# Trunk of feed-forward, hybrid recurrent and attention phases with residual norms

A Trainium2 kernel in raw Bass, and a series of changes to it. Each change is traced through the code, then its result is given.

The kernel runs six phases, four feed-forward, one hybrid and one attention, over a residual `h` of eight 128-row tiles kept in SBUF. Weights stream through a ring of four slots: the sync engine loads `raw`, the scalar engine, and for two hybrid blocks the vector engine, rounds it into `whi`, the vector engine forms the remainder `wlo`, and the tensor engine multiplies both parts into PSUM banks. Blocks are numbered across all phases, and `s_raw`, `s_whi`, `s_wlo` and `s_blk` order each slot's reuse. The vector engine adds each finished sum into `h` and raises `s_h`; `residual_hi` and `residual_lo` then build the next phase's weighted input `xn`. A phase returns the work of its last tiles as `before`, and the next phase issues those callbacks among its first weight conversions.

## The inputs

The reference program's inputs, by name, type and shape:

~~~text
x: float32 [1, 256, 1024]
norm_ff1: float32 [2, 1024]
ffn1_gate: float32 [2, 1024, 2816]
ffn1_up: float32 [2, 1024, 2816]
ffn1_down: float32 [2, 2816, 1024]
norm_mix: float32 [2, 1024]
norm_ff2: float32 [2, 1024]
ffn2_gate: float32 [2, 1024, 2816]
ffn2_up: float32 [2, 1024, 2816]
ffn2_down: float32 [2, 2816, 1024]
hyb_w_in: float32 [1, 1024, 4624]
ssd_conv_w: float32 [1, 4, 1536]
ssd_conv_b: float32 [1, 1536]
ssd_dt_bias: float32 [1, 16]
ssd_a_log: float32 [1, 16]
ssd_d: float32 [1, 16]
ssd_norm: float32 [1, 1024]
lru_conv_w: float32 [1, 4, 1024]
lru_conv_b: float32 [1, 1024]
lru_w_ra: float32 [1, 16, 64, 64]
lru_b_ra: float32 [1, 1024]
lru_w_ix: float32 [1, 16, 64, 64]
lru_b_ix: float32 [1, 1024]
lru_lambda: float32 [1, 1024]
hyb_w_out: float32 [1, 2048, 1024]
dif_w_qkv: float32 [1, 1024, 3072]
dif_lq1: float32 [1, 64]
dif_lk1: float32 [1, 64]
dif_lq2: float32 [1, 64]
dif_lk2: float32 [1, 64]
dif_subln: float32 [1, 128]
dif_w_o: float32 [1, 1024, 1024]
final_norm: float32 [1024]
~~~

## The kernel

This version passes the check below. Parts that the changes do not touch are left out, as marked.

~~~python
import math
from contextlib import ExitStack
import numpy as np
import concourse.bass as bass
from concourse import mybir
P = 128
D, T, FF = 1024, 256, 2816
DT, FT = D // P, FF // P
TC = T // P
F32, F32R, BF16 = mybir.dt.float32, mybir.dt.float32r, mybir.dt.bfloat16
ALU, ACT, AX = mybir.AluOpType, mybir.ActivationFunctionType, mybir.AxisListType.X
EPS = 1e-6
RING = 4
WARM = 11
KD = FT // 2
SLOT = KD * P
XBC, LW = 1536, 1024
NX, NL = XBC // P, LW // P
HEADS, HD = 16, 64
AH = 8
COL_Z, COL_XBC, COL_DT = 0, 1024, 2560
COL_GATE, COL_XB = 2576, 3600
LAMBDA_INIT = 0.8 - 0.6 * math.exp(-0.3 * 1)
MASKED = -3.0e38
SQRT_UP = 2.0 ** 40
PHASES = [("ffn", 0), ("hyb", 0), ("ffn", 1), ("ffn", 2), ("att", 0), ("ffn", 3)]
PAIRS = {"ffn": FT + DT, "hyb": 18 + DT, "att": 12 + DT // 2}
# ... lines 28 to 33 left out
NVEC = _at
# ... lines 35 to 38 left out
NCON = _at
def norm_weight(phases, n):
    if n == len(phases):
        return VEC["final_norm"]
# ... lines 43 to 46 left out
def trunk(nc, a, out, phases=PHASES):
    ctx = ExitStack()
    with ctx:
        def sb(name, shape, dt=F32):
            return ctx.enter_context(nc.sbuf_tensor(name, shape, dt))
        def sem(name):
            return ctx.enter_context(nc.semaphore(name))
# ... lines 54 to 69 left out
        cs_rows = nc.dram_tensor("cs_rows", (HEADS, T), F32, kind="Internal").ap()
        psum = ctx.enter_context(nc.psum_tensor("psum", [P, 8, 512], F32))
        banks = [psum[:, i, :] for i in range(8)]
        scores_ps = psum[:, 5:7, :]
        def cst(name):
            lo_, hi_ = CON[name]
            return con[:, lo_:hi_]
        ones = cst("ones")
        s_vec = sem("s_vec")
        s_ones = sem("s_ones")
        s_const = sem("s_const")
        s_x = [sem(f"s_x{i}") for i in range(4)]
        s_eps = sem("s_eps")
        s_raw = [sem(f"s_raw{i}") for i in range(RING)]
        s_whi = sem("s_whi")
        s_wlo = sem("s_wlo")
        s_blk = sem("s_blk")
        s_h = sem("s_h")
        s_hr = sem("s_hr")
        s_xhi = sem("s_xhi")
        s_xlo = sem("s_xlo")
        s_sq = sem("s_sq")
        s_acc = sem("s_acc")
        s_table = sem("s_table")
        s_warm = sem("s_warm")
        s_xsq = sem("s_xsq")
        s_xadd = sem("s_xadd")
        s_stat = sem("s_stat")
        s_rms = sem("s_rms")
        s_rb = sem("s_rb")
        s_gu = sem("s_gu")
        s_cor = sem("s_cor")
        s_gn = sem("s_gn")
        s_silu = sem("s_silu")
        s_hu = sem("s_hu")
        s_hhi = sem("s_hhi")
        s_hlo = sem("s_hlo")
        s_fw = sem("s_fw")
        s_fin = sem("s_fin")
        s_out = sem("s_out")
        first = [0]
        for kind, _ in phases:
            first.append(first[-1] + PAIRS[kind])
        def hidden_before(n):
            return FT * sum(1 for kind, _ in phases[:n] if kind == "ffn")
# ... lines 115 to 120 left out
        def tile_of(buf, s, k):
            return buf[:, s, 0:k * P].rearrange("p (k m) -> p k m", k=k)
        def load(sp, b, s, src, k, ring_full=True):
            if ring_full and not (isinstance(b, int) and b < RING):
                sp.wait_ge(s_wlo, b - RING + 1)
            sp.dma_start(tile_of(raw, s, k), src).then_inc(s_raw[s], 16)
        def load_x(sp, i):
            tiles = slice(2 * i, 2 * i + 2)
            sp.dma_start(h[:, tiles, :], a["xT"].rearrange("(d p) t -> p d t", p=P)[:, tiles, :]).then_inc(s_x[i], 16)
        def split_hi(act, b, s, k, turn, ring_full=True):
            if ring_full and not (isinstance(b, int) and b < RING):
                act.wait_ge(s_blk, b - RING + 1)
            act.wait_ge(s_raw[s], turn * 16 + 16)
            act.activation(whi[:, s, 0:k * P], raw[:, s, 0:k * P], ACT.Copy).then_inc(s_whi, 1)
        def split_lo(dve, b, s, k):
            dve.wait_ge(s_whi, b + 1)
            dve.tensor_tensor(wlo[:, s, 0:k * P], raw[:, s, 0:k * P], whi[:, s, 0:k * P].bitcast(F32),
                              ALU.subtract).then_inc(s_wlo, 1)
        def multiply(pe, b, s, k, x, k0, acc, start=True, stop=True, need=None, part=None):
            hi, lo = tile_of(whi, s, k), tile_of(wlo, s, k)
            pe.wait_ge(s_whi, b + 1)
            for j in part or range(k):
                t = k0 + j
                if need:
                    need(t)
                pe.matmul(acc, hi[:, j, :], x[:, t, 0, :], start=start and j == 0, stop=False)
                pe.matmul(acc, hi[:, j, :], x[:, t, 1, :], start=False, stop=False)
            pe.wait_ge(s_wlo, b + 1)
            for j in part or range(k):
                mm = pe.matmul(acc, lo[:, j, :], x[:, k0 + j, 0, :], start=False, stop=stop and j == k - 1)
            if j == k - 1:
                mm.then_inc(s_blk, 1)
        def multiply_wide(pe, b, s, k, x, k0, acc, start=True, stop=True, need=None):
            hi, lo = tile_of(whi, s, k), tile_of(wlo, s, k)
            pe.wait_ge(s_whi, b + 1)
            for j in range(k):
                t = k0 + j
                if need:
                    need(t)
                pe.matmul(acc, hi[:, j, :], x[:, t, :, :], start=start and j == 0, stop=False)
            pe.wait_ge(s_wlo, b + 1)
            for j in range(k):
                mm = pe.matmul(acc[:, T:2 * T], lo[:, j, :], x[:, k0 + j, 0, :], start=False,
                               stop=stop and j == k - 1)
            mm.then_inc(s_blk, 1)
        def wide(g, m):
            return banks[(2 + m, m)[g]]
        def wide_parts(g):
            pair = psum[:, 2:4, :] if g == 0 else psum[:, 0:2, :]
            return pair[:, :, 0:T], pair[:, :, T:2 * T]
        def half(pair, m):
            return banks[pair % 2][:, m * T:(m + 1) * T]
        def both(pair):
            return banks[pair % 2][:, :].rearrange("p (g t) -> p g t", g=2)
        def convert_hi(act, pair, k, ring_full=True, blocks=2):
            for b in (2 * pair, 2 * pair + 1)[:blocks]:
                split_hi(act, b, b % RING, k, b // RING, ring_full)
        def convert_lo(dve, pair, k, hi_of_second=False, between=lambda: None):
            b = 2 * pair
            split_lo(dve, b, b % RING, k)
            between()
            b += 1
            if hi_of_second:
                s = b % RING
                dve.wait_ge(s_blk, b - RING + 1)
                dve.wait_ge(s_raw[s], b // RING * 16 + 16)
                dve.tensor_copy(whi[:, s, 0:k * P], raw[:, s, 0:k * P]).then_inc(s_whi, 1)
            split_lo(dve, b, b % RING, k)
        def read_out(eng, pair):
            if pair < 0:
                return
            n = max(m for m in range(len(phases)) if first[m] <= pair)
            kind, j = phases[n][0], pair - first[n]
            inner = {"ffn": FT, "hyb": 18, "att": 12}[kind]
            if j >= inner:
                eng.wait_ge(s_h, DT * n + (j - inner + 1) * (2 if kind == "att" else 1))
            elif kind == "ffn":
                eng.wait_ge(s_gu, hidden_before(n) + j + 1)
            elif kind == "hyb":
# ... lines 200 to 204 left out
        def fresh(eng, n, d):
            if n == 0:
                eng.wait_ge(s_x[d // 2], 16)
            else:
                eng.wait_ge(s_h, DT * (n - 1) + d + 1)
        def residual_hi(act, n, d):
            fresh(act, n, d)
            w = norm_weight(phases, n) + d
            if n == len(phases):
                act.activation(fin[:, d, :], h[:, d, :], ACT.Copy, scale=vec[:, w:w + 1]).then_inc(s_fw, 1)
                return
            act.activation(xn[:, d, 0, :], h[:, d, :], ACT.Copy, scale=vec[:, w:w + 1]).then_inc(s_xhi, 1)
        def residual_lo(dve, n, d):
            if n == len(phases):
                return
            if n:
                dve.wait_ge(s_h, DT * (n - 1) + d + 1)
            dve.wait_ge(s_xhi, DT * n + d + 1)
            w = norm_weight(phases, n) + d
            dve.scalar_tensor_tensor(xn[:, d, 1, :], h[:, d, :], vec[:, w:w + 1],
                                     xn[:, d, 0, :].bitcast(F32), ALU.mult, ALU.subtract).then_inc(s_xlo, 1)
        xsq = arena[:, 4096:4096 + DT * T].rearrange("p (d t) -> p d t", d=DT)
        def input_squares(act, d):
            act.activation(xsq[:, d:d + 2, :], h[:, d:d + 2, :], ACT.Square).then_inc(s_xsq, 1)
        def input_sums(dve):
            dve.wait_ge(s_xsq, DT // 2)
            dve.tensor_tensor(xsq[:, 0:4, :], xsq[:, 0:4, :], xsq[:, 4:8, :], ALU.add).then_inc(s_xadd, 1)
            dve.wait_ge(s_xadd, 1)
            dve.tensor_tensor(xsq[:, 0:2, :], xsq[:, 0:2, :], xsq[:, 2:4, :], ALU.add).then_inc(s_xadd, 1)
            dve.wait_ge(s_xadd, 2)
            dve.tensor_tensor(sumsq[:], xsq[:, 0, :], xsq[:, 1, :], ALU.add).then_inc(s_xadd, 1)
        def squares_before(n):
            return n - 1
# ... lines 238 to 249 left out
        def sums_bank(n):
            wide_phase = n == len(phases) or phases[n][0] == "ffn"
            return banks[4 if wide_phase else 2][:, 0:T]
        def token_sums(pe, n):
# ... lines 254 to 263 left out
            if end:
                pe.wait_ge(s_sq, (DT - 1) * (squares_before(n) + 1))
                mm = pe.matmul(sums_bank(n), ones, sq[:], start=False, stop=True)
            mm.then_inc(s_stat, 1)
        def token_rms(act, n):
            act.wait_ge(s_stat, n + 1)
            if n:
                act.wait_ge(s_rb, n)
            act.activation(rms[:], sums_bank(n), ACT.Sqrt, scale=1.0 / D, bias=eps[:, 0:1]).then_inc(s_rms, 1)
        def token_scale(dve, n):
            dve.wait_ge(s_rms, n + 1)
            dve.reciprocal(rb[:], rms[:]).then_inc(s_rb, 1)
            dve.wait_ge(s_rb, n + 1)
        def add_residual(dve, n, d, acc, scale):
            dve.wait_ge(s_acc, DT * squares_before(n) + d + 1)
            dve.scalar_tensor_tensor(h[:, d, :], acc, scale, h[:, d, :], ALU.mult, ALU.add).then_inc(s_h, 1)
        def ffn_matrices(i):
            pre = "ffn1" if i % 2 == 0 else "ffn2"
            return [a[f"{pre}_{m}"][i // 2] for m in ("gate", "up", "down")]
# ... lines 283 to 285 left out
            def gate_up(it, ring_full):
                for s in range(RING):
                    c = it * (2 * P) + (s // 2) * P
                    load(sp, it * RING + (b0 + s), s,
                         (gate, up)[s % 2][:, bass.ds(c, P)].rearrange("(k p) m -> p k m", p=P), DT, ring_full)
# ... lines 291 to 303 left out
        def ffn_tensor(pe, n, i):
            p0, p1, hb = first[n], first[n] + FT, hidden_before(n)
            def gate_up(p, g, need=None, before_up=lambda: None):
                for m in range(2):
                    if m == 1:
                        before_up()
                    multiply_wide(pe, p * 2 + m, 2 * g + m, DT, xn, 0, wide(g, m), need=need if m == 0 else None)
            def down(p, g, need=None):
                for m in range(2):
                    multiply_wide(pe, p * 2 + m, 2 * g + m, KD, hid, m * KD, wide(0, g), start=m == 0, stop=m == 1,
                                  need=need)
# ... lines 315 to 330 left out
        def ffn_scalar(act, n, i, before):
            p0, t0, hb = first[n], 2 * first[n] // RING, hidden_before(n)
            def corrections(p, g):
                act.wait_ge(s_blk, p * 2 + 2)
                act.activation(cor[:, g, :, :], wide_parts(g)[1], ACT.Copy).then_inc(s_cor, 1)
            def silu(q, g):
                act.wait_ge(s_gn, q + 1)
                act.activation(act_g[:, g, :], gu[:, g, 0, :], ACT.Silu).then_inc(s_silu, 1)
            def hidden_hi(q, g, j):
                act.wait_ge(s_hu, q + 1)
                act.activation(hid[:, bass.ds(j, 1), 0, :].rearrange("p a t -> p (a t)"), hu[:, g, :],
                               ACT.Copy).then_inc(s_hhi, 1)
# ... lines 343 to 351 left out
                        input_squares(act, d)
                else:
                    convert_hi(act, p0 + g, DT, n > 0)
            token_rms(act, n)
            for it in range(1, FT // 2):
                for g in range(2):
                    for m in range(2):
                        split_hi(act, it * 4 + (2 * p0 + 2 * g + m), 2 * g + m, DT, it + t0)
                        if m == 0:
                            corrections(it * 2 + (p0 - 2 + g), g)
                    silu(it * 2 + (hb - 2 + g), g)
                    hidden_hi(it * 2 + (hb - 2 + g), g, it * 2 + (g - 2))
            for e in range(DT):
                if e < 2:
                    corrections(p0 + FT - 2 + e, e)
                    silu(hb + FT - 2 + e, e)
                    hidden_hi(hb + FT - 2 + e, e, FT - 2 + e)
                else:
                    residual_hi(act, n + 1, e - 2)
                convert_hi(act, p0 + FT + e, KD)
            return [lambda: residual_hi(act, n + 1, DT - 2), lambda: residual_hi(act, n + 1, DT - 1)]
        def ffn_vector(dve, n, i, before):
            p0, hb = first[n], hidden_before(n)
            def merge(p, q, g, early=False):
                dve.wait_ge(s_blk, p * 2 + 2)
                if not early:
                    dve.wait_ge(s_hlo, q - 1)
                dve.wait_ge(s_cor, q + 1)
                dve.tensor_tensor(gu[:, g, :, :], wide_parts(g)[0], cor[:, g, :, :], ALU.add).then_inc(s_gu, 1)
            def normalize(q, g):
                dve.wait_ge(s_gu, q + 1)
                dve.tensor_tensor(gu[:, g, :, :], gu[:, g, :, :], rb2, ALU.mult).then_inc(s_gn, 1)
            def product(q, g):
                dve.wait_ge(s_gn, q + 1)
                dve.wait_ge(s_silu, q + 1)
                dve.tensor_tensor(hu[:, g, :], act_g[:, g, :], gu[:, g, 1, :], ALU.mult).then_inc(s_hu, 1)
            def hidden_lo(q, g, j):
                dve.wait_ge(s_hhi, q + 1)
                v = hid[:, bass.ds(j, 1), :, :].rearrange("p a b t -> p (a b) t")
                dve.tensor_tensor(v[:, 1, :], hu[:, g, :], v[:, 0, :].bitcast(F32), ALU.subtract).then_inc(s_hlo, 1)
            def step(it, g, early=False):
                q = it * 2 + (hb - 2 + g)
                split_lo(dve, it * 4 + (2 * p0 + 2 * g), 2 * g, DT)
                merge(it * 2 + (p0 - 2 + g), q, g, early)
                normalize(q, g)
                split_lo(dve, it * 4 + (2 * p0 + 2 * g + 1), 2 * g + 1, DT)
                product(q, g)
                hidden_lo(q, g, it * 2 + (g - 2))
            for g in range(2):
                before[g]()
                if p0 + g == 0:
                    for d in range(1, DT):
                        residual_lo(dve, 0, d)
                    split_lo(dve, 0, 0, DT)
                    split_lo(dve, 1, 1, DT)
                    input_sums(dve)
                else:
                    convert_lo(dve, p0 + g, DT)
            token_scale(dve, n)
            if n == 0:
                for g in range(2):
                    step(1, g, True)
            with dve.Fori(2 if n == 0 else 1, FT // 2) as it:
                for g in range(2):
                    step(it, g)
            for e in range(DT):
                if e < 2:
                    q = hb + FT - 2 + e
                    merge(p0 + FT - 2 + e, q, e)
                    normalize(q, e)
                    product(q, e)
                    hidden_lo(q, e, FT - 2 + e)
                else:
                    down_out(dve, n, e - 2)
                convert_lo(dve, p0 + FT + e, KD)
            return [lambda: down_out(dve, n, DT - 2), lambda: down_out(dve, n, DT - 1)]
        def down_out(dve, n, d):
            p = first[n] + FT + d
            dve.wait_ge(s_blk, 2 * p + 2)
            if n:
                dve.wait_ge(s_acc, DT * squares_before(n) + d + 1)
            acc = wide(0, d % 2)
            dve.scalar_tensor_tensor(h[:, d, :], acc[:, T:2 * T], 0.5, h[:, d, :], ALU.mult, ALU.add).then_inc(s_hr, 1)
            dve.wait_ge(s_hr, hidden_before(n) // FT * DT + d + 1)
            dve.scalar_tensor_tensor(h[:, d, :], acc[:, 0:T], 0.5, h[:, d, :], ALU.mult, ALU.add).then_inc(s_h, 1)
            residual_lo(dve, n + 1, d)
        s_hw = sem("s_hw")
# ... lines 439 to 485 left out
        def grid(at, n, width=T):
            return arena[:, at:at + n * width].rearrange("p (n t) -> p n t", n=n)
# ... lines 488 to 503 left out
        X_, E_, U_, L_, D_, M_, DTR, DTA, NCS, ECS = row[:10]
        tok = small[:, 0:80]
        lam8 = small[:, 80:88]
        lt = [small[:, 88 + 8 * k:96 + 8 * k] for k in range(6)]
        arms = small[:, 136:138]
        yrms = small[:, 150:154].rearrange("p (g c) -> p g c", g=2)
        yrb = small[:, 154:158].rearrange("p (g c) -> p g c", g=2)
        ident, tri = cst("ident"), cst("tri")
        def seg_pair(m):
            return seg if m % 2 == 0 else seg_z if m < 4 else seg_p
        def seg_of(hd):
            return seg_pair(hd // 2)[:, hd % 2, :]
        def gate_of(k):
            return xbc[:, 8 + 2 * k:10 + 2 * k, :] if k < 2 else sz[:, 2 * k - 4:2 * k - 2, :]
        def lx(t):
            return xbc[:, 8 + t, :] if t < 4 else lx_hi[:, t - 4, :]
        CONV = [8, 9, 10, 11, 0, 1, 2, 3, 4, 5, 6, 7]
        ROUNDED_BY_VECTOR = (15, 16)
        OUT_BLOCKS = [(0, 0), (1, 0), (0, 1), (1, 1)] + [(d, q) for d in range(2, DT) for q in range(2)]
        def column(name, c):
            return vec[:, VEC[name] + c:VEC[name] + c + 1]
        CB_BANK = (6, 2)
        def conv_tile(ct):
            if ct < NX:
                return xbc[:, CONV[ct], :], "ssd_conv", NX, CONV[ct]
            return lx(ct - NX), "lru_conv", NL, ct - NX
        def hyb_weights(pool):
            pool.memset(arena[:, 7168:9216], 0.0).then_inc(s_zero, 1)
            pool.wait_ge(s_zero, 1)
            for g, name in enumerate(("lru_w_ra", "lru_w_ix")):
                w = a[name][0].rearrange("(t q) i j -> q i t j", q=2)
                for q in range(2):
                    pool.dma_start(lrw[64 * q:64 * q + 64, :, g, 64 * q:64 * q + 64], w[q]).then_inc(s_hw, 16)
            pool.dma_start(wdt, a["hyb_w_in"][0][:, COL_DT:COL_DT + HEADS].rearrange("(k p) m -> p k m", p=P)
                           ).then_inc(s_hw, 16)
        def hyb_sync(sp, n, i):
            b = 2 * first[n]
# ... lines 541 to 558 left out
        def hyb_tensor(pe, n, i):
            p0 = first[n]
            def dt_product():
                pe.wait_ge(s_wdt, 1)
                for k in range(DT):
                    mm = pe.matmul(banks[3][0:HEADS, 0:T], wdt[:, k, :], h[:, k, :], start=k == 0, stop=k == DT - 1)
                mm.then_inc(s_dtp, 1)
            def rows_to_tokens():
                pe.wait_ge(s_cs, 1)
                for k, r in enumerate((DTR[:, 0:P], DTR[:, P:T], NCS[:, 0:P], NCS[:, P:T], ECS[:, 0:P])):
                    mm = pe.transpose(banks[3][:, 16 * k:16 * k + 16], r, ident[0:HEADS, 0:HEADS])
                mm.then_inc(s_tokp, 1)
            def c_dot_b():
                pe.wait_ge(s_xc, 4)
                pe.wait_ge(s_rms, n + 1)
                for g in range(2):
                    bm, cm, out_ = xbc[:, 8 + g, :], xbc[:, 10 + g, :], banks[CB_BANK[g]]
                    pe.matmul(out_[:, 0:T], bm[:, 0:P], cm, start=True, stop=True)
                    pe.matmul(out_[:, T:T + P], bm[:, P:T], cm[:, P:T], start=True, stop=True).then_inc(s_cbp, 1)
            def x_to_tokens(g):
                pe.wait_ge(s_xc, 6 + 2 * g)
# ... lines 580 to 583 left out
                for c in range(TC):
                    for m in range(2):
                        mm = pe.transpose(banks[(4, 2)[g % 2]][:, (2 * c + m) * P:(2 * c + m + 1) * P],
                                          xbc[:, 2 * g + m, c * P:(c + 1) * P], ident)
                mm.then_inc(s_xtp, 1)
            def head_y(hd):
                t, q = hd // 2, hd % 2
# ... lines 591 to 597 left out
                pe.matmul(o[:, P:T], xtok[:, 1, HD * hd:HD * hd + HD], v[:, T:3 * P], start=False,
                          stop=True).then_inc(s_y, 1)
            def lru_gates(t):
                if t == 0:
# ... lines 602 to 608 left out
                pe.matmul(o[:, 0:T], lrw[:, t, 0, :], lx(t), start=True, stop=True)
                pe.matmul(o[:, T:2 * T], lrw[:, t, 1, :], lx(t), start=True, stop=True).then_inc(s_gp, 1)
            def group_sums(g):
                pe.wait_ge(s_ysq, 2 * g + 2)
                if g:
                    pe.wait_ge(s_gs, 2 * NL)
                for c in range(TC):
                    for k in range(4):
                        mm = pe.matmul(banks[2 + g][:, T + c:T + c + 1],
                                       sz[:, 4 * g + k, c * P:(c + 1) * P], ones[:, 0:1], start=k == 0, stop=k == 3)
                mm.then_inc(s_ysum, 1)
            def group_scale(g):
                pe.wait_ge(s_yrb, g + 1)
                if g:
                    pe.wait_ge(s_yn, 4)
                for c in range(TC):
                    mm = pe.matmul(banks[2][:, c * P:(c + 1) * P], yrb[:, g, c:c + 1].to_broadcast([P, P]), ident,
                                   start=True, stop=True)
                mm.then_inc(s_ybc, 1)
            after = {s: [] for s in range(18)}
            after[0] += [dt_product]
# ... lines 630 to 641 left out
            for j in range(18):
                read_out(pe, p0 + j - 2)
                for m in range(2):
                    b = 2 * (p0 + j) + m
                    multiply(pe, b, b % RING, DT, xn, 0, half(p0 + j, m),
                             need=(lambda t: pe.wait_ge(s_xlo, DT * n + t + 1)) if j + m == 0 else None)
                if j == 0:
                    token_sums(pe, n)
                for task in after[j]:
                    task()
            def ready(t):
                pe.wait_ge(s_ylo if t < 8 else s_blo, t % 8 + 1)
            for k, (d, q) in enumerate(OUT_BLOCKS):
# ... lines 655 to 657 left out
                multiply(pe, b, b % RING, DT, hid, 8 * q, half(p0 + 18 + d, 0), start=q == 0, stop=q == 1,
                         need=ready if d == 0 else None)
        def hyb_scalar(act, n, i, before):
            p0 = first[n]
            def conv_first(j):
# ... lines 663 to 668 left out
            def conv_silu(j):
                for m in range(2):
                    act.wait_ge(s_tap, 6 * j + 5 + m)
                    o = conv_tile(2 * j + m)[0]
                    act.activation(o, o, ACT.Silu).then_inc(s_xc, 1)
# ... lines 674 to 681 left out
            def softplus_ln():
                act.wait_ge(s_spu, 2)
                act.activation(L_, U_, ACT.Ln).then_inc(s_spl, 1)
                act.activation(lt[3], lt[2], ACT.Ln).then_inc(s_spl, 1)
# ... lines 686 to 706 left out
            def mult_of_lru(k):
                act.wait_ge(s_v, 3 * k + 2)
                act.activation(lr[:, :, :], lr[:, :, :], ACT.Sqrt, scale=SQRT_UP).then_inc(s_mu, 1)
            def silu_z(k):
                act.wait_ge(s_pr, 12 + 2 * k)
                v = sz[:, 4 * k:4 * k + 4, :]
                act.activation(v, v, ACT.Silu).then_inc(s_sz, 1)
            def gelu(k):
                act.wait_ge(s_pr, 15 + k)
                v = gate_of(k)
                act.activation(v, v, ACT.Gelu_apprx_tanh).then_inc(s_gl, 1)
            def lru_hi(k):
                act.wait_ge(s_yb, k + 1)
                for m in range(2):
                    act.activation(hid[:, 8 + 2 * k + m, 0, :], gate_of(k)[:, m, :], ACT.Copy).then_inc(s_bhi, 1)
            def group_rms(g):
                act.wait_ge(s_ysum, g + 1)
                act.activation(yrms[:, g, :], banks[2 + g][:, T:T + TC], ACT.Sqrt, scale=1.0 / 512,
                               bias=eps[:, 0:1]).then_inc(s_yrms, 1)
            def y_hi(t):
                act.wait_ge(s_yn, t + 1)
                act.activation(hid[:, t, 0, :], xbc[:, t, :], ACT.Copy).then_inc(s_yhi, 1)
# ... lines 729 to 767 left out
        def hyb_vector(dve, n, i, before):
            p0 = first[n]
            links = [0]
            def link(ins):
                ins.then_inc(s_sp, 1)
                links[0] += 1
                dve.wait_ge(s_sp, links[0])
            def scaled(j, dst):
                dve.wait_ge(s_blk, 2 * (p0 + j) + 2)
                dve.tensor_tensor(dst, both(p0 + j), rb2, ALU.mult).then_inc(s_pr, 1)
            def conv_taps(j):
# ... lines 779 to 801 left out
            def softplus_u():
                dve.wait_ge(s_spe, 5)
                dve.tensor_scalar(U_, E_, 1.0, None, ALU.add).then_inc(s_spu, 1)
                dve.tensor_scalar(lt[2], lt[1], 1.0, None, ALU.add).then_inc(s_spu, 1)
                dve.wait_ge(s_spu, 2)
            def softplus_ratio(u, d, m):
                link(dve.tensor_scalar(d, u, -1.0, None, ALU.add))
                link(dve.tensor_scalar(m, d, 0.0, None, ALU.is_equal))
                link(dve.tensor_tensor(d, d, m, ALU.add))
                link(dve.reciprocal(d, d))
            def softplus_end(x, e, l, d, m, out_):
                link(dve.tensor_tensor(l, l, m, ALU.add))
                link(dve.tensor_tensor(e, e, d, ALU.mult))
                link(dve.tensor_tensor(l, l, e, ALU.mult))
                link(dve.scalar_tensor_tensor(out_, x, 0.0, l, ALU.max, ALU.add))
            def steps_of_dt():
                dve.wait_ge(s_spl, 2)
                softplus_end(X_, E_, L_, D_, M_, DTR)
                link(dve.tensor_scalar(DTA, DTR, arms[0:HEADS, 0:1], -1.0, ALU.mult, ALU.mult))
# ... lines 821 to 831 left out
            def take_tok():
                dve.wait_ge(s_tokp, 1)
                dve.tensor_copy(tok, banks[3][:, 0:80]).then_inc(s_tok, 1)
                dve.wait_ge(s_tok, 1)
# ... lines 836 to 858 left out
            def decay_products(m):
                dve.wait_ge(s_dec, 2 * m + 2)
                v = seg_pair(m)
                dve.tensor_tensor(v, v, cbm[:, m // 4, :].unsqueeze(1).to_broadcast([P, 2, 3 * P]),
                                  ALU.mult).then_inc(s_m, 1)
            def take_y(t):
                dve.wait_ge(s_y, 2 * t + 2)
                dve.scalar_tensor_tensor(xbc[:, t, :], xbc[:, t, :], column("ssd_d", t), banks[6][:, 0:T], ALU.mult,
                                         ALU.add).then_inc(s_yr, 1)
# ... lines 868 to 882 left out
            def gate_scaled(k):
                if k >= 2:
                    dve.wait_ge(s_ysum, 1)
                scaled(14 + k, gate_of(k))
# ... lines 887 to 898 left out
            def y_rrms(g):
                dve.wait_ge(s_yrms, g + 1)
                dve.reciprocal(yrb[:, g, :], yrms[:, g, :]).then_inc(s_yrb, 1)
            def y_norm(g):
                dve.wait_ge(s_ybc, g + 1)
                dve.wait_ge(s_yg, 2 * g + 2)
                for t in range(4 * g, 4 * g + 4):
                    dve.scalar_tensor_tensor(xbc[:, t, :], xbc[:, t, :], column("ssd_norm", t), banks[2][:, 0:T],
                                             ALU.mult, ALU.mult).then_inc(s_yn, 1)
            def y_lo(t):
                dve.wait_ge(s_yn, t + 1)
                dve.wait_ge(s_yhi, t + 1)
                dve.tensor_tensor(hid[:, t, 1, :], xbc[:, t, :], hid[:, t, 0, :].bitcast(F32),
                                  ALU.subtract).then_inc(s_ylo, 1)
# ... lines 913 to 923 left out
            for m in range(8):
                todo[10 + m] += [lambda m=m: take_y(m)]
            todo[13] += [lambda: lru_mult2(0)]
            todo[17] += [lambda: lru_mult2(1), lambda: lru_out(0), lambda: y_rrms(0)]
            todo[18] += [lambda: y_norm(0), lambda: y_rrms(1), lambda: lru_scan(1), lambda: lru_out(1)]
            todo[18] += [lambda: lru_lo(0)] + [lambda t=t: y_lo(t) for t in range(4)]
            todo[19] += [lambda: lru_lo(1)]
            for j in range(10):
                todo[j + 2] += [lambda j=j: conv_taps(j)]
            todo[7] += [scale_of_lambda]
            def read_pair(j):
                if j < 10:
                    scaled(j, pad[:, j % 2, :, 3:3 + T])
                elif j < 14:
                    scaled(j, sz[:, 2 * (j - 10):2 * (j - 10) + 2, :])
                else:
                    gate_scaled(j - 14)
            for s in range(20):
                if s == 0:
                    before[0]()
                if s >= 2:
                    read_pair(s - 2)
                if 9 <= s < 17:
                    decay_products(s - 9)
                if s == 8:
                    take_tok()
                if 8 <= s < 16:
                    exponents(s - 8)
                if s == 19:
                    y_norm(1)
                    for t in range(4, 8):
                        y_lo(t)
                convert_lo(dve, p0 + s, DT, s in ROUNDED_BY_VECTOR, before[1] if s == 0 else lambda: None)
                if s == 1:
                    token_scale(dve, n)
                for task in todo[s]:
                    task()
            for k in (2, 3):
                lru_out(k)
            for k in (2, 3):
                lru_lo(k)
            def out_tile(d, between=lambda: None):
                p = p0 + 18 + d
                dve.wait_ge(s_blk, 2 * (p0 + 18) + OUT_BLOCKS.index((d, 1)) + 1)
                add_residual(dve, n, d, half(p, 0), 1.0)
                between()
                residual_lo(dve, n + 1, d)
            for s in range(20, 26):
                out_tile(s - 20, lambda: convert_lo(dve, p0 + s, DT))
            return [lambda: out_tile(DT - 2), lambda: out_tile(DT - 1)]
        def lxb(k):
            return xbc[:, 8:12, :] if k == 0 else lx_hi[:, :, :]
        def hyb_gpsimd(pool, n):
            def lru_ix(k):
                pool.wait_ge(s_gs, 8 * k + 8)
                pool.tensor_tensor(li[:, :, :], li[:, :, :], lxb(k), ALU.mult).then_inc(s_ix, 1)
# ... lines 980 to 1043 left out
        O_BANK, OT_BANK, VT_BANK = (2, 2, 6, 2), (3, 3, 3, 5), (4, 4, 4, 5)
# ... lines 1045 to 1048 left out
        QB = [(0, P), (P, W3)]
        def out_acc(n, k):
            if k < 4:
                return (half(first[n] + 12, 0), half(first[n] + 13, 0), banks[4][:, 0:T], banks[7][:, 0:T])[k]
            return half(first[n] + 12 + k // 2, k % 2)
# ... lines 1054 to 1075 left out
        def att_tensor(pe, n, i):
            p0 = first[n]
            def lambda_sums():
                pe.wait_ge(s_lam, 1)
                pe.matmul(banks[3][:, 0:2], ones[0:64, :], lprod, start=True, stop=True).then_inc(s_lamp, 1)
            def scale_to_tokens():
                pe.wait_ge(s_rb, n + 1)
                for c in range(TC):
                    mm = pe.matmul(banks[3][:, 2 + c:3 + c], rb[:, c * P:(c + 1) * P], ident[:, 0:1], start=True,
                                   stop=True)
                mm.then_inc(s_rbt, 1)
            def scores(t):
                pe.wait_ge(s_qr, t + 1)
# ... lines 1089 to 1094 left out
                for rows, cols, at_, to in ((0, P, 0, P), (P, T, P, W3)):
                    for c in range(2):
                        q, k = (qr[64 * c:64 * c + 64, t % 2, g, :] for g in range(2))
                        mm = pe.matmul(banks[5 + c][:, at_:to], q[:, rows:rows + P], k[:, 0:cols], start=False,
                                       stop=to == W3)
                mm.then_inc(s_sc, 1)
            def weights_turned(t):
                pe.wait_ge(s_at1, 5 * t + 5)
                if t:
                    pe.wait_ge(s_ats, t)
                for k in range(3):
                    mm = pe.transpose(banks[7][:, k * P:k * P + P], aa[:, t % 2, k * P:k * P + P], ident)
                mm.then_inc(s_tr, 1)
            def v_turned(i):
                pe.wait_ge(s_vraw, i + 1)
# ... lines 1110 to 1113 left out
                for c in range(TC):
                    for m in range(2):
                        mm = pe.transpose(banks[VT_BANK[i]][:, (2 * c + m) * P:(2 * c + m + 1) * P],
                                          vf[:, i % 2, m * T + c * P:m * T + c * P + P], ident)
                mm.then_inc(s_vtp, 1)
            def outputs(i):
                pe.wait_ge(s_vt, i + 1)
# ... lines 1121 to 1127 left out
                for m in range(2):
# ... lines 1129 to 1133 left out
                    mm = pe.matmul(o[:, P:T], ats[:, t, T:W3], v1, start=False, stop=True)
                mm.then_inc(s_o, 1)
            def outputs_turned(i):
                pe.wait_ge(s_on, i + 1)
# ... lines 1138 to 1144 left out
                for k in range(4):
                    mm = pe.transpose(banks[OT_BANK[i]][:, k * P:(k + 1) * P], on[:, i % 2, k, :], ident)
                mm.then_inc(s_ot, 1)
            after = {s: [] for s in range(12)}
            after[1] += [lambda_sums, scale_to_tokens]
# ... lines 1150 to 1158 left out
            for j in range(12):
# ... lines 1160 to 1166 left out
                for task in after[j]:
                    task()
            def out_block(k, part=None):
                b = 2 * (p0 + 12) + k
                if part is None or part[0] == 0:
# ... lines 1172 to 1177 left out
                multiply(pe, b, b % RING, DT, hid, 0, out_acc(n, k),
                         need=(lambda t: pe.wait_ge(s_olo, t // 2 + 1)) if k == 0 else None, part=part)
            out_block(0, range(0, 2))
            v_turned(3)
# ... lines 1182 to 1195 left out
            for k in range(4, DT):
                out_block(k)
        def att_scalar(act, n, i, before):
            p0 = first[n]
            def lambda_exp():
                act.wait_ge(s_lamp, 1)
                act.wait_ge(s_rbt, 1)
                act.activation(lexp, banks[3][:, 0:2], ACT.Exp).then_inc(s_lame, 1)
# ... lines 1204 to 1210 left out
            def take_weights(t):
                act.wait_ge(s_tr, t + 1)
                act.activation(ats[:, t, :], banks[7][:, 0:W3], ACT.Copy).then_inc(s_ats, 1)
            def take_scale():
                act.wait_ge(s_rbt, 1)
                act.activation(rtok, banks[3][:, 2:2 + TC], ACT.Copy).then_inc(s_rtok, 1)
            def take_qk(t):
                act.wait_ge(s_blk, 2 * (p0 + t) + 2)
                if t >= 2:
                    act.wait_ge(s_qt[t % 2], 64 * (t // 2))
                    act.wait_ge(s_t1, t - 1)
                act.activation(qk[:, t % 2, :, :], both(p0 + t), ACT.Copy).then_inc(s_qraw, 1)
            def take_v(i):
                act.wait_ge(s_blk, 2 * (p0 + AH + i) + 2)
                if i >= 2:
                    act.wait_ge(s_vtp, i - 1)
# ... lines 1227 to 1235 left out
            def output_rms(i):
# ... lines 1237 to 1243 left out
                act.activation(orms[:, i % 2, :], oss[:, i % 2, :], ACT.Sqrt, scale=1.0 / P,
                               bias=eps[:, 0:1]).then_inc(s_orms, 1)
            def output_hi(i):
                act.wait_ge(s_ot, i + 1)
                act.activation(hid[:, 2 * i:2 * i + 2, 0, :], banks[OT_BANK[i]][:, :].rearrange("p (m t) -> p m t", m=2),
                               ACT.Copy, scale=wsub).then_inc(s_ohi, 1)
# ... lines 1250 to 1286 left out
        def att_vector(dve, n, i, before):
# ... lines 1288 to 1303 left out
            def rope_tables():
                dve.tensor_tensor(rb_cos, rb[:], cst("cos"), ALU.mult).then_inc(s_rope, 1)
                dve.tensor_tensor(rb_sin, rb[:], cst("sin"), ALU.mult).then_inc(s_rope, 1)
                dve.wait_ge(s_rope, 2)
# ... lines 1308 to 1328 left out
                def link(ins):
                    ins.then_inc(s_at1, 1)
                    c[0] += 1
                    dve.wait_ge(s_at1, c[0])
# ... lines 1333 to 1342 left out
            def output_norm(i):
                dve.wait_ge(s_orms, i + 1)
                dve.reciprocal(orb[:, i % 2, :], orms[:, i % 2, :]).then_inc(s_orb, 1)
                dve.wait_ge(s_orb, i + 1)
                if i >= 2:
                    dve.wait_ge(s_ot, i - 1)
                dve.tensor_tensor(on[:, i % 2, :, :], banks[O_BANK[i]][:, :].rearrange("p (k e) -> p k e", k=4),
                                  orb[:, i % 2, :].unsqueeze(2).to_broadcast([P, 4, P]), ALU.mult).then_inc(s_on, 1)
            def output_lo(i):
                dve.wait_ge(s_ohi, i + 1)
                dve.scalar_tensor_tensor(hid[:, 2 * i:2 * i + 2, 1, :],
                                         banks[OT_BANK[i]][:, :].rearrange("p (m t) -> p m t", m=2), wsub,
                                         hid[:, 2 * i:2 * i + 2, 0, :].bitcast(F32), ALU.mult,
                                         ALU.subtract).then_inc(s_olo, 1)
            todo = {s: [] for s in range(14)}
            todo[0] += [lambda_products]
            todo[2] += [lambda_value]
            for t in range(AH):
                todo[t + 4] += [lambda t=t: maxima(t)]
            for t in range(AH):
                todo[t + 3] += [lambda t=t: rope(t)]
            for t in range(AH):
                todo[t + 4] += [lambda t=t: head_weights(t)]
            todo[12] += [lambda: output_norm(0)]
            todo[13] += [lambda: output_norm(1)]
            for s in range(14):
                if s == 0:
                    before[0]()
                if s == 13:
                    output_lo(0)
                convert_lo(dve, p0 + s, DT, between=before[1] if s == 0 else lambda: None)
                if s == 1:
                    token_scale(dve, n)
                    rope_tables()
                for task in todo[s]:
                    task()
            output_lo(1)
            output_norm(2)
            output_norm(3)
            output_lo(2)
            output_lo(3)
            def out_pair(e, between=lambda: None):
                p = p0 + 12 + e
                dve.wait_ge(s_blk, 2 * p + 2)
                for m in range(2):
                    add_residual(dve, n, 2 * e + m, out_acc(n, 2 * e + m), 1.0)
                between()
                for m in range(2):
                    residual_lo(dve, n + 1, 2 * e + m)
# ... lines 1392 to 1394 left out
        def att_gpsimd(pool, n):
            pool.memset(places["qt"], 0.0).then_inc(s_qz, 1)
# ... lines 1397 to 1420 left out
        def _(act):
            act.wait_ge(s_eps, 1)
            act.activation(small[:, 0:1], eps[:, 0:1], ACT.Sqrt).then_inc(s_table, 1)
            act.wait_ge(s_vec, 16)
            before = [lambda: residual_hi(act, 0, 0), lambda: None]
# ... lines 1426 to 1431 left out
        def _(dve):
            dve.memset(eps[:], EPS).then_inc(s_eps, 1)
            dve.memset(rb[:], 0.0).then_inc(s_warm, 1)
            dve.wait_ge(s_vec, 16)
# ... lines 1436 to 1456 left out
MATRICES = ["ffn1_gate", "ffn1_up", "ffn1_down", "ffn2_gate", "ffn2_up", "ffn2_down", "hyb_w_in", "hyb_w_out",
# ... lines 1458 to 1460 left out
    def put(name, v):
        con[:, CON[name][0]:CON[name][1]] = v
# ... lines 1463 to 1480 left out
def kernel(**inputs):
# ... lines 1482 to 1500 left out
    args = {k: nc.dram_tensor(f"in_{k}", v.shape, _mybir.dt.from_np(v.dtype), kind="ExternalInput").ap()
            for k, v in arrays.items()}
    out = nc.dram_tensor("out_h", (D, T), _mybir.dt.float32, kind="ExternalOutput").ap()
# ... lines 1504 to 1507 left out
~~~

## The check

Each version is built for the chip and then run in the instruction-level simulator with its race detector on. The run must end, and the outputs must be finite and agree with the reference within bounds. A version can fail by a data race (a PSUM bank conflict among them), a semaphore race, a deadlock, NaN or inf, wrong values, a read of memory that it has not written, or a refusal by the build. The simulator fills memory that was never written with NaN and refuses most reads of bytes that still belong to an earlier tile.

## Change 1, to the kernel above

~~~diff
--- before.py
+++ after.py
@@ -953,7 +953,7 @@
                     y_norm(1)
                     for t in range(4, 8):
                         y_lo(t)
-                convert_lo(dve, p0 + s, DT, s in ROUNDED_BY_VECTOR, before[1] if s == 0 else lambda: None)
+                convert_lo(dve, p0 + s, DT, s in ROUNDED_BY_VECTOR)
                 if s == 1:
                     token_scale(dve, n)
                 for task in todo[s]:
@@ -1366,11 +1366,11 @@
             todo[12] += [lambda: output_norm(0)]
             todo[13] += [lambda: output_norm(1)]
             for s in range(14):
-                if s == 0:
-                    before[0]()
+                if s < 2:
+                    before[s]()
                 if s == 13:
                     output_lo(0)
-                convert_lo(dve, p0 + s, DT, between=before[1] if s == 0 else lambda: None)
+                convert_lo(dve, p0 + s, DT)
                 if s == 1:
                     token_scale(dve, n)
                     rope_tables()
~~~

In `hyb_vector`, `convert_lo` no longer receives `before[1]` at step 0, and in `att_vector` `before[1]` moves from between the first pair's `split_lo` calls to the start of step 1. Two things are to be checked: whether the last tile's `down_out` is issued for every wait on `s_h` and `s_xlo` in the `hyb` phase, and whether `att_vector`'s second `split_lo` needs nothing that follows `before[1]`.

`ffn_vector` issues `down_out` for tiles 0 to 5 in its own loop and returns tiles 6 and 7 as `before[0]` and `before[1]`. The step loop of `hyb_vector` now calls only `before[0]()`, so tile 7 gets no `down_out`. `s_h` reaches 7, and `s_xlo` reaches 8 from phase 0 plus 7, which is 15.

In `hyb_tensor` the first block waits `s_xlo` at `DT * n + t + 1`, which for n = 1 and t = 7 is 16. The vector queue's next `residual_lo` is in `out_tile`, behind `token_scale` at step 1, which waits `s_rms` at 2. `token_rms` needs `s_stat` at 2, and this phase's `token_sums(pe, n)` stands on the tensor queue after the j = 0 pair, behind the wait for 16. The circle is closed. `residual_hi` for tile 7 likewise waits `s_h` at 8.

`att_vector` issues both callbacks, one per step, but attention is phase 4 and lies behind this phase on the vector queue. Its second `split_lo` is never reached.

Verdict: it deadlocks.

Result: the version deadlocked.

~~~text
DeadlockException: Deadlock detected!
simulate(): machine quiescent with 44 timeline(s) still parked — deadlock:
  core 0 I-1070: parked on DeviceAcquire { device: Engine { engine: PE, component: WAIT_STAGE }, role: OTHER, parts: DeviceParts { mask: 65535, mode: 0 } }
  core 0 I-1070: parked on SemWait { wait: SyncWait { sync_type: semaphore, id: 118, ant_name: Some("s_xlo"), wait_mode: sem_ge_imm, wait_value: Some(16), wait_reg: None }, receive_overhead_ns: 29 }
  core 0 I-1071: parked on DeviceAcquire { device: Engine { engine: PE, component: WAIT_STAGE }, role: OTHER, parts: DeviceParts { mask: 65535, mode: 0 } }
  core 0 I-1073: parked on DeviceAcquire { device: Engine { engine: PE, component: WAIT_STAGE }, role: OTHER, parts: DeviceParts { mask: 65535, mode: 0 } }
[cut]
~~~

## Change 2, to the kernel above

~~~diff
--- before.py
+++ after.py
@@ -367,6 +367,8 @@
                     silu(hb + FT - 2 + e, e)
                     hidden_hi(hb + FT - 2 + e, e, FT - 2 + e)
                 else:
+                    if n + 1 == len(phases) and e == 2:
+                        act.activation(small[:, 4:5], eps[:, 0:1], ACT.Sqrt).then_inc(s_table, 1)
                     residual_hi(act, n + 1, e - 2)
                 convert_hi(act, p0 + FT + e, KD)
             return [lambda: residual_hi(act, n + 1, DT - 2), lambda: residual_hi(act, n + 1, DT - 1)]
@@ -397,16 +399,16 @@
                 split_lo(dve, it * 4 + (2 * p0 + 2 * g + 1), 2 * g + 1, DT)
                 product(q, g)
                 hidden_lo(q, g, it * 2 + (g - 2))
-            for g in range(2):
-                before[g]()
-                if p0 + g == 0:
-                    for d in range(1, DT):
-                        residual_lo(dve, 0, d)
-                    split_lo(dve, 0, 0, DT)
-                    split_lo(dve, 1, 1, DT)
-                    input_sums(dve)
-                else:
-                    convert_lo(dve, p0 + g, DT)
+            before[0]()
+            if n == 0:
+                for d in range(1, DT):
+                    residual_lo(dve, 0, d)
+                split_lo(dve, 0, 0, DT)
+                split_lo(dve, 1, 1, DT)
+                input_sums(dve)
+            else:
+                convert_lo(dve, p0, DT, between=before[1])
+            convert_lo(dve, p0 + 1, DT)
             token_scale(dve, n)
             if n == 0:
                 for g in range(2):
@@ -519,7 +521,9 @@
             return xbc[:, 8 + t, :] if t < 4 else lx_hi[:, t - 4, :]
         CONV = [8, 9, 10, 11, 0, 1, 2, 3, 4, 5, 6, 7]
         ROUNDED_BY_VECTOR = (15, 16)
-        OUT_BLOCKS = [(0, 0), (1, 0), (0, 1), (1, 1)] + [(d, q) for d in range(2, DT) for q in range(2)]
+        OUT_BLOCKS = [(d, q) for q in range(2) for d in range(DT)]
+        def out_sum(d):
+            return banks[(5, 7, 6, 4, 0, 1, 2, 3)[d]][:, 0:T]
         def column(name, c):
             return vec[:, VEC[name] + c:VEC[name] + c + 1]
         CB_BANK = (6, 2)
~~~

The change adds a `Sqrt` activation before the final norm, issues `before[1]` inside the first `convert_lo` of later `ffn` phases, reorders `OUT_BLOCKS` by `q`, and defines `out_sum`. Two things are to be checked: whether `before[1]`'s waits can be met between the two `split_lo` calls, and whether each tile's sum in `half(p0 + 18 + d, 0)` stays intact from its first block until `add_residual` reads it.

After `hyb`, `before[1]` is `out_tile(DT - 1)`. With p0 = 30 and `OUT_BLOCKS.index((7, 1))` = 15 it waits `s_blk` at 96 + 15 + 1 = 112, the last `hyb` block, which needs no split of block 113. The vector queue comes to it only past `hyb`'s earlier `out_tile` calls.

`out_tile(0)` waits `s_blk` at 96 + 8 + 1 = 105, and only then does `add_residual` lift `s_h` from 8 to 9. Blocks 96 and 97 are (0, 0) and (1, 0), so `s_blk` reads 98. Block 98 is (2, 0). `half(p0 + 18 + d, 0)` is `banks[pair % 2]`, so it starts in the columns that hold tile 0's unfinished sum, and `read_out` frees pair p0 + 18 at `s_h` 9. The tensor engine waits for 9, the vector engine for 105.

The splits close a second knot: step 19 ends at block 99, and later `convert_lo` calls run in `between()`, after that same wait, so `s_blk` could not pass 100. `out_sum` defines eight separate places, yet the `multiply` call and `out_tile` still name `half`.

Verdict: it deadlocks.

Result: the version deadlocked.

~~~text
DeadlockException: Deadlock detected!
simulate(): machine quiescent with 6 timeline(s) still parked — deadlock:
  Core 0: DVE waits for PE, PE waits for DVE.
  The program has branches, so an instruction said to be still to come may never run.
  Core 0: DVE is stuck at I-7784 (EventSemaphore, just before kernel.py:279): s_blk (Sem114) is 98 and must be >= 105. PE I-2273 (Matmult, kernel.py:150) would add 1, but comes 24 instructions after I-2248, where PE is stuck; 93 more instructions would add to it.
  Core 0: PE is stuck at I-2248 (EventSemaphore, just before kernel.py:146): s_h (Sem115) is 8 and must be >= 9. DVE I-7785 (TensorScalarPtr, kernel.py:279) would add 1, but comes 1 instruction after I-7784, where DVE is stuck; 39 more instructions would add to it.
[cut]
~~~

## Change 3, to the kernel above

This one passes the check and is taken as given; later changes start from it.

~~~diff
--- before.py
+++ after.py
@@ -175,10 +175,9 @@
         def convert_hi(act, pair, k, ring_full=True, blocks=2):
             for b in (2 * pair, 2 * pair + 1)[:blocks]:
                 split_hi(act, b, b % RING, k, b // RING, ring_full)
-        def convert_lo(dve, pair, k, hi_of_second=False, between=lambda: None):
+        def convert_lo(dve, pair, k, hi_of_second=False):
             b = 2 * pair
             split_lo(dve, b, b % RING, k)
-            between()
             b += 1
             if hi_of_second:
                 s = b % RING
@@ -939,8 +938,8 @@
                 else:
                     gate_scaled(j - 14)
             for s in range(20):
-                if s == 0:
-                    before[0]()
+                if s < 2:
+                    before[s]()
                 if s >= 2:
                     read_pair(s - 2)
                 if 9 <= s < 17:
@@ -953,7 +952,7 @@
                     y_norm(1)
                     for t in range(4, 8):
                         y_lo(t)
-                convert_lo(dve, p0 + s, DT, s in ROUNDED_BY_VECTOR, before[1] if s == 0 else lambda: None)
+                convert_lo(dve, p0 + s, DT, s in ROUNDED_BY_VECTOR)
                 if s == 1:
                     token_scale(dve, n)
                 for task in todo[s]:
@@ -1366,11 +1365,11 @@
             todo[12] += [lambda: output_norm(0)]
             todo[13] += [lambda: output_norm(1)]
             for s in range(14):
-                if s == 0:
-                    before[0]()
+                if s < 2:
+                    before[s]()
                 if s == 13:
                     output_lo(0)
-                convert_lo(dve, p0 + s, DT, between=before[1] if s == 0 else lambda: None)
+                convert_lo(dve, p0 + s, DT)
                 if s == 1:
                     token_scale(dve, n)
                     rope_tables()
~~~

## Change 4, on top of change 3

~~~diff
--- before.py
+++ after.py
@@ -175,9 +175,10 @@
         def convert_hi(act, pair, k, ring_full=True, blocks=2):
             for b in (2 * pair, 2 * pair + 1)[:blocks]:
                 split_hi(act, b, b % RING, k, b // RING, ring_full)
-        def convert_lo(dve, pair, k, hi_of_second=False):
+        def convert_lo(dve, pair, k, hi_of_second=False, between=lambda: None):
             b = 2 * pair
             split_lo(dve, b, b % RING, k)
+            between()
             b += 1
             if hi_of_second:
                 s = b % RING
@@ -952,7 +953,7 @@
                     y_norm(1)
                     for t in range(4, 8):
                         y_lo(t)
-                convert_lo(dve, p0 + s, DT, s in ROUNDED_BY_VECTOR)
+                convert_lo(dve, p0 + s, DT, s in ROUNDED_BY_VECTOR, before[1] if s == 0 else lambda: None)
                 if s == 1:
                     token_scale(dve, n)
                 for task in todo[s]:
~~~

The change gives `convert_lo` its `between` callback again and has `hyb_vector` pass `before[1]` through it at step 0, leaving the `before[s]()` lines as they are. Two things are to be checked: whether `before[1]`'s waits can be met between the two `split_lo` calls, and whether `hyb_vector` adds the last tile's `down_out` into `h` and raises `s_h` exactly once.

Between the two `split_lo` calls of pair 30, `before[1]` is `down_out(dve, 0, 7)` and waits `s_blk` at 2 * 29 + 2 = 60. Block 59 was split in phase 0, so block 61 is not needed. `residual_lo` then waits `s_h` at 8, raised by this call, and `s_xhi` at 16, whose `residual_hi` itself waits for that 8. This call can complete.

The step loop still runs `before[s]()` for `s < 2`, so step 1 issues the same closure again. Its n is 0, so `if n:` skips the wait on `s_acc`, and `s_blk` has already reached 60. The first `scalar_tensor_tensor` therefore rewrites `h[:, 7, :]` at once. `add_residual` shows the guard for rewriting this tile: `s_acc` at `DT * squares_before(n) + d + 1`, here 8, which covers the reads of `h` for the squares. The Trainium skill's page "Trainium Architecture — The Big Picture" says engines synchronize only through semaphores, and none orders those reads before this write.

The repeated call also adds into `h` a second time and lifts `s_h` to 9, but the unguarded write is its first instruction.

Verdict: it fails with a data race.

Result: the version failed with a data race.

~~~text
RaceCondition: Single-core race (core 0)
WRITE(h) without proper synchronization with prior op READ(h) which is Pool instruction #26, but this WRITE is only synchronized with Pool instructions through #5.
Prior Instruction I-8920 :  PL TensorTensor wait:S[s_acc]>=7 out=[dt.float32@sq_set:[[256, 128], [1, 256]]] in=[dt.float32@h_set+1792:[[2048, 128], [1, 256]], dt.float32@h_set+1792:[[2048, 128], [1, 256]]] op=AluOpType.mult  update:S[s_sq]++1
[cut]
~~~
